# Rescheduling the expert phase: rows placed beside the query and activity blocks, and four heads projected in full

A Trainium2 kernel in raw Bass, reviewed for correctness before it was run.

## The reference

~~~python
import math
import jax, jax.numpy as jnp
from jax import lax
import numpy as np
D_MODEL = 1024
BATCH = 1
SEQ = 512
DEPTH = 1
DEC_BATCH = 8
DEC_SEQ = 1
PAST_LEN = 4096
PAGE_SIZE = 128
H_A = 4
DK_A = 128
DV_A = 128
CONV_W = 4
H_B = 4
DK_B = 128
DV_B = 256
ROPE_BASE = 10000.0
CHUNK = 64
N_KEYS = 128
N_EXPERTS = N_KEYS * N_KEYS
PEER_HEADS = 8
PEER_DQ = 256
PEER_TOPK = 16
PEER_BLOCK = 128
EPS = 1e-6
QA = H_A * DK_A
VA = H_A * DV_A
QB = H_B * DK_B
VB = H_B * DV_B
CONV_CH = 2 * QA + VA
IN_SIZES = (CONV_CH, VA, H_A, H_A, QB, QB, VB, VB, D_MODEL, D_MODEL)
IN_DIM = CONV_CH + VA + 2 * H_A + 2 * QB + 2 * VB + 2 * D_MODEL
kernel_name = "hybrid_deltanet_retention_peer_step"
def rmsnorm(x, g):
    xf = x.astype(jnp.float32)
    y = xf * lax.rsqrt(jnp.mean(xf * xf, axis=-1, keepdims=True) + EPS)
    return (y * g.astype(jnp.float32)).astype(x.dtype)
def l2norm(x):
    xf = x.astype(jnp.float32)
    return xf * lax.rsqrt(jnp.sum(xf * xf, axis=-1, keepdims=True) + EPS)
def split_cols(t, sizes):
    out, o = [], 0
    for s in sizes:
        out.append(t[..., o:o + s])
        o += s
    return out
def chunk_len(L):
    return CHUNK if L % CHUNK == 0 else L
def to_chunks(t, C):
    B, L = t.shape[0], t.shape[1]
    return t.reshape((B, L // C, C) + t.shape[2:]).swapaxes(2, 3)
def from_chunks(o):
    B, N, H, C, D = o.shape
    return o.swapaxes(2, 3).reshape(B, N * C, H, D)
def causal_conv(x, buf, w):
    L = x.shape[1]
    xp = jnp.concatenate([buf.astype(x.dtype), x], axis=1)
    out = xp[:, 0:L] * w[0]
    for i in range(1, CONV_W):
        out = out + xp[:, i:i + L] * w[i]
    return jax.nn.silu(out), xp[:, -(CONV_W - 1):]
def rope(x, pos):
    half = x.shape[-1] // 2
    inv = ROPE_BASE ** (-jnp.arange(half, dtype=jnp.float32) / half)
    ang = pos[:, None] * inv[None, :]
    cos = jnp.cos(ang)[None, :, None, :]
    sin = jnp.sin(ang)[None, :, None, :]
    x1, x2 = x[..., :half], x[..., half:]
    return jnp.concatenate([x1 * cos - x2 * sin, x2 * cos + x1 * sin], axis=-1)
def gated_delta(q, k, v, beta, logd, S0):
    f32 = jnp.float32
    C = chunk_len(q.shape[1])
    q, k, v = (to_chunks(t.astype(f32), C) for t in (q, k, v))
    beta, logd = to_chunks(beta, C), to_chunks(logd, C)
    G = jnp.cumsum(logd, axis=-1)
    tril = jnp.tril(jnp.ones((C, C), bool))
    strict = jnp.tril(jnp.ones((C, C), bool), -1)
    decay_in = jnp.exp(jnp.where(tril, G[..., :, None] - G[..., None, :], -jnp.inf))
    kb = k * beta[..., None]
    Lmat = jnp.where(strict, jnp.einsum('bnhid,bnhjd->bnhij', kb, k) * decay_in, 0.0)
    eye = jnp.eye(C, dtype=f32)
    T = lax.linalg.triangular_solve(Lmat + eye, jnp.broadcast_to(eye, Lmat.shape),
                                    left_side=True, lower=True, unit_diagonal=True)
    u = jnp.einsum('bnhij,bnhje->bnhie', T, v * beta[..., None])
    w = jnp.einsum('bnhij,bnhjd->bnhid', T, kb * jnp.exp(G)[..., None])
    qk = jnp.einsum('bnhid,bnhjd->bnhij', q, k) * decay_in
    qg = q * jnp.exp(G)[..., None]
    kd = k * jnp.exp(G[..., -1:] - G)[..., None]
    gC = jnp.exp(G[..., -1])
    def step(S, xs):
        u_c, w_c, qk_c, qg_c, kd_c, g_c = xs
        v_new = u_c - jnp.einsum('bhcd,bhde->bhce', w_c, S)
        o = jnp.einsum('bhcd,bhde->bhce', qg_c, S) + jnp.einsum('bhij,bhje->bhie', qk_c, v_new)
        S = S * g_c[..., None, None] + jnp.einsum('bhcd,bhce->bhde', kd_c, v_new)
        return S, o
    xs = tuple(jnp.moveaxis(t, 1, 0) for t in (u, w, qk, qg, kd, gC))
    S, o = lax.scan(step, S0.astype(f32), xs)
    return from_chunks(jnp.moveaxis(o, 0, 1)), S
def retention(q, k, v, S0):
    f32 = jnp.float32
    C = chunk_len(q.shape[1])
    q, k, v = (to_chunks(t.astype(f32), C) for t in (q, k, v))
    logg = jnp.log1p(-(2.0 ** (-5.0 - jnp.arange(H_B, dtype=f32))))
    idx = jnp.arange(C, dtype=f32)
    tril = jnp.tril(jnp.ones((C, C), bool))
    D = jnp.exp(jnp.where(tril[None], (idx[:, None] - idx[None, :])[None] * logg[:, None, None], -jnp.inf))
    q_dec = jnp.exp((idx[None, :] + 1.0) * logg[:, None])
    k_dec = jnp.exp((C - 1.0 - idx[None, :]) * logg[:, None])
    gC = jnp.exp(C * logg)
    inner = jnp.einsum('bnhij,bnhje->bnhie', jnp.einsum('bnhid,bnhjd->bnhij', q, k) * D, v)
    qd = q * q_dec[:, :, None]
    kd = k * k_dec[:, :, None]
    def step(S, xs):
        inner_c, qd_c, kd_c, v_c = xs
        o = inner_c + jnp.einsum('bhcd,bhde->bhce', qd_c, S)
        S = S * gC[:, None, None] + jnp.einsum('bhcd,bhce->bhde', kd_c, v_c)
        return S, o
    xs = tuple(jnp.moveaxis(t, 1, 0) for t in (inner, qd, kd, v))
    S, o = lax.scan(step, S0.astype(f32), xs)
    return from_chunks(jnp.moveaxis(o, 0, 1)), S
def token_mixers(xn, conv_buf, s_delta, s_ret, pos, w_in, conv_w, a_log, dt_bias,
                 gn_a, gn_b, w_br_a, w_br_b, w_out):
    f32 = jnp.float32
    B, L, _ = xn.shape
    proj = jnp.einsum('bld,de->ble', xn, w_in)
    qkv_a, gate_a, b_a, a_a, q_b, k_b, v_b, gate_b, sel_a, sel_b = split_cols(proj, IN_SIZES)
    qkv_a, conv_new = causal_conv(qkv_a, conv_buf, conv_w)
    q_a, k_a, v_a = split_cols(qkv_a, (QA, QA, VA))
    q_a = l2norm(q_a.reshape(B, L, H_A, DK_A)) * (DK_A ** -0.5)
    k_a = l2norm(k_a.reshape(B, L, H_A, DK_A))
    v_a = v_a.reshape(B, L, H_A, DV_A)
    beta = jax.nn.sigmoid(b_a.astype(f32))
    logd = -jnp.exp(a_log.astype(f32)) * jax.nn.softplus(a_a.astype(f32) + dt_bias.astype(f32))
    o_a, s_delta_new = gated_delta(q_a, k_a, v_a, beta, logd, s_delta)
    o_a = rmsnorm(o_a, gn_a) * jax.nn.silu(gate_a.reshape(B, L, H_A, DV_A).astype(f32))
    o_a = o_a.reshape(B, L, VA).astype(xn.dtype)
    q_b = rope(q_b.reshape(B, L, H_B, DK_B).astype(f32), pos)
    k_b = rope(k_b.reshape(B, L, H_B, DK_B).astype(f32), pos) * (DK_B ** -0.5)
    v_b = v_b.reshape(B, L, H_B, DV_B)
    o_b, s_ret_new = retention(q_b, k_b, v_b, s_ret)
    o_b = rmsnorm(o_b, gn_b) * jax.nn.silu(gate_b.reshape(B, L, H_B, DV_B).astype(f32))
    o_b = o_b.reshape(B, L, VB).astype(xn.dtype)
    merged = (jax.nn.sigmoid(sel_a) * jnp.einsum('blv,vd->bld', o_a, w_br_a)
              + jax.nn.sigmoid(sel_b) * jnp.einsum('blv,vd->bld', o_b, w_br_b))
    return jnp.einsum('bld,de->ble', merged, w_out), conv_new, s_delta_new, s_ret_new
def peer(h, w_q, keys, u_tab, v_tab):
    T = h.shape[0]
    nblk = -(-T // PEER_BLOCK)
    hp = jnp.pad(h, ((0, nblk * PEER_BLOCK - T), (0, 0))).reshape(nblk, PEER_BLOCK, D_MODEL)
    n_cand = PEER_TOPK * PEER_TOPK
    def block(xb):
        q = jnp.einsum('td,de->te', xb, w_q).reshape(PEER_BLOCK, PEER_HEADS, 2, PEER_DQ // 2)
        s = jnp.einsum('thpd,hpkd->thpk', q, keys).astype(jnp.float32)
        s_top, i_top = lax.top_k(s, PEER_TOPK)
        cand = (s_top[:, :, 0, :, None] + s_top[:, :, 1, None, :]).reshape(PEER_BLOCK, PEER_HEADS, n_cand)
        cand_idx = (i_top[:, :, 0, :, None] * N_KEYS + i_top[:, :, 1, None, :]).reshape(PEER_BLOCK, PEER_HEADS, n_cand)
        best, sel = lax.top_k(cand, PEER_TOPK)
        eidx = jnp.take_along_axis(cand_idx, sel, axis=-1)
        gate = jax.nn.softmax(best, axis=-1)
        act = jax.nn.gelu(jnp.einsum('td,thkd->thk', xb, u_tab[eidx]).astype(jnp.float32), approximate=False)
        coef = (gate * act).astype(xb.dtype)
        return jnp.einsum('thk,thkd->td', coef, v_tab[eidx])
    return lax.map(block, hp).reshape(nblk * PEER_BLOCK, D_MODEL)[:T]
def trunk(x, conv_buf, s_delta, s_ret, pos, layer_w, norm_final):
    (norm_mix, w_in, conv_w, a_log, dt_bias, gn_a, gn_b, w_br_a, w_br_b, w_out,
     norm_ffn, peer_wq, peer_keys, peer_u, peer_v) = layer_w
    B, L, _ = x.shape
    h = x
    convs, deltas, rets = [], [], []
    for l in range(DEPTH):
        m, c_new, sd_new, sr_new = token_mixers(
            rmsnorm(h, norm_mix[l]), conv_buf[l], s_delta[l], s_ret[l], pos,
            w_in[l], conv_w[l], a_log[l], dt_bias[l], gn_a[l], gn_b[l], w_br_a[l], w_br_b[l], w_out[l])
        h = h + m
        f = peer(rmsnorm(h, norm_ffn[l]).reshape(B * L, D_MODEL), peer_wq[l], peer_keys[l], peer_u[l], peer_v[l])
        h = h + f.reshape(B, L, D_MODEL)
        convs.append(c_new)
        deltas.append(sd_new)
        rets.append(sr_new)
    return rmsnorm(h, norm_final), jnp.stack(convs), jnp.stack(deltas), jnp.stack(rets)
def setup_inputs(seed: int = 0) -> dict:
    key = jax.random.key(seed)
    ks = jax.random.split(key, 24)
    def nrm(k, shape, scale):
        return jax.random.normal(k, shape, jnp.float32) * scale
    dt = jnp.exp(jax.random.uniform(ks[9], (DEPTH, H_A), jnp.float32, math.log(1e-3), math.log(1e-1)))
    return {
        "x_prompt": nrm(ks[0], (BATCH, SEQ, D_MODEL), 1.0),
        "x_sample": nrm(ks[1], (DEC_BATCH, DEC_SEQ, D_MODEL), 1.0),
        "state_conv_a": nrm(ks[2], (DEPTH, DEC_BATCH, CONV_W - 1, CONV_CH), 1.0),
        "state_delta": nrm(ks[3], (DEPTH, DEC_BATCH, H_A, DK_A, DV_A), DK_A ** -0.5),
        "state_ret": nrm(ks[4], (DEPTH, DEC_BATCH, H_B, DK_B, DV_B), 0.5),
        "norm_mix": 1.0 + nrm(ks[5], (DEPTH, D_MODEL), 0.02),
        "w_in": nrm(ks[6], (DEPTH, D_MODEL, IN_DIM), D_MODEL ** -0.5),
        "conv_w": nrm(ks[7], (DEPTH, CONV_W, CONV_CH), CONV_W ** -0.5),
        "a_log": jnp.log(jax.random.uniform(ks[8], (DEPTH, H_A), jnp.float32, 1.0, 16.0)),
        "dt_bias": dt + jnp.log(-jnp.expm1(-dt)),
        "gn_a": 1.0 + nrm(ks[10], (DEPTH, DV_A), 0.02),
        "gn_b": 1.0 + nrm(ks[11], (DEPTH, DV_B), 0.02),
        "w_br_a": nrm(ks[12], (DEPTH, VA, D_MODEL), VA ** -0.5),
        "w_br_b": nrm(ks[13], (DEPTH, VB, D_MODEL), VB ** -0.5),
        "w_out": nrm(ks[14], (DEPTH, D_MODEL, D_MODEL), D_MODEL ** -0.5),
        "norm_ffn": 1.0 + nrm(ks[15], (DEPTH, D_MODEL), 0.02),
        "peer_wq": nrm(ks[16], (DEPTH, D_MODEL, PEER_HEADS * PEER_DQ), D_MODEL ** -0.5),
        "peer_keys": nrm(ks[17], (DEPTH, PEER_HEADS, 2, N_KEYS, PEER_DQ // 2), (PEER_DQ // 2) ** -0.5),
        "peer_u": nrm(ks[18], (DEPTH, N_EXPERTS, D_MODEL), D_MODEL ** -0.5),
        "peer_v": nrm(ks[19], (DEPTH, N_EXPERTS, D_MODEL), PEER_HEADS ** -0.5),
        "norm_final": 1.0 + nrm(ks[20], (D_MODEL,), 0.02),
    }
def reference(x_prompt, x_sample, state_conv_a, state_delta, state_ret,
              norm_mix, w_in, conv_w, a_log, dt_bias, gn_a, gn_b, w_br_a, w_br_b, w_out,
              norm_ffn, peer_wq, peer_keys, peer_u, peer_v, norm_final):
    layer_w = (norm_mix, w_in, conv_w, a_log, dt_bias, gn_a, gn_b, w_br_a, w_br_b, w_out,
               norm_ffn, peer_wq, peer_keys, peer_u, peer_v)
    B, L = x_prompt.shape[0], x_prompt.shape[1]
    Bs, Ls = x_sample.shape[0], x_sample.shape[1]
    zero_conv = jnp.zeros((DEPTH, B, CONV_W - 1, CONV_CH), x_prompt.dtype)
    zero_delta = jnp.zeros((DEPTH, B, H_A, DK_A, DV_A), jnp.float32)
    zero_ret = jnp.zeros((DEPTH, B, H_B, DK_B, DV_B), jnp.float32)
    pos_p = jnp.arange(L, dtype=jnp.float32)
    y_prompt, conv_p, delta_p, ret_p = trunk(x_prompt, zero_conv, zero_delta, zero_ret, pos_p, layer_w, norm_final)
    pos_s = PAST_LEN + jnp.arange(Ls, dtype=jnp.float32)
    y_sample, conv_s, delta_s, ret_s = trunk(x_sample, state_conv_a, state_delta, state_ret, pos_s, layer_w, norm_final)
    return (y_prompt, y_sample,
            conv_p.astype(x_prompt.dtype), delta_p.astype(x_prompt.dtype), ret_p.astype(x_prompt.dtype),
            conv_s.astype(state_conv_a.dtype), delta_s.astype(state_delta.dtype), ret_s.astype(state_ret.dtype))
_drawn_inputs = setup_inputs
def setup_inputs(seed=0):
    import zlib
    import numpy as np
    out = dict(_drawn_inputs(seed))
    spreads = {}
    factors = {'gn_a': 30.494, 'gn_b': 33.738, 'norm_final': 25.67, 'norm_ffn': 13.162}
    for name, (base, spread) in spreads.items():
        noise = np.random.default_rng([zlib.crc32(name.encode()), seed]).standard_normal(out[name].shape)
        drawn = base * np.exp(spread * noise) if base else spread * noise
        out[name] = __import__('jax').numpy.asarray(drawn.astype(out[name].dtype))
    for name, factor in factors.items():
        out[name] = (out[name] * factor).astype(out[name].dtype)
    return out
~~~

## The kernel before

This version passed the check below.

Parts that the change does not touch are left out, as marked.

~~~python
import numpy as np
from contextlib import ExitStack
import concourse.bass as bass
from concourse import mybir
F32 = mybir.dt.float32
F32R = mybir.dt.float32r
U32 = mybir.dt.uint32
ALU = mybir.AluOpType
ACT = mybir.ActivationFunctionType
AX = mybir.AxisListType
ds = bass.ds
P = 128
D = 1024
DC = D // P
NP_TOK = 512
NS = 8
T = NP_TOK + NS
HALF = T // 2
NT = 5
ROWS = [P, P, P, P, NS]
H = 4
DK = 128
DV_B = 256
QA = H * DK
CONV_W = 4
CONV_CH = 3 * QA
CT = CONV_CH // P
PAD = CONV_W - 1
VB = H * DV_B
IN_DIM = CONV_CH + QA + 2 * H + 2 * H * DK + 2 * VB + 2 * D
COL_GATE_A = CONV_CH
COL_BA = COL_GATE_A + QA
COL_QK_B = COL_BA + 2 * H
COL_V_B = COL_QK_B + 2 * H * DK
COL_GATE_B = COL_V_B + VB
COL_SEL_A = COL_GATE_B + VB
COL_SEL_B = COL_SEL_A + D
EPS = 1e-6
PAST_LEN = 4096
NK = 128
PH = 8
TOPK = 16
GROUP = 32
STACK = 2 * GROUP + NS
HP = 2 * PH
WCOLS = 256
LEVELS = 7
HK = PH * TOPK
NE = NK * NK
PER_ROW = HK * NS // P
RING = 7
DEEP = 3
AHEAD = 5
BT = NP_TOK - P
WROW = D + BT
VALUE_SLOT = D + 2 * P
VALUES = 10
ROWS_FROM = 8
FULL = 3
QUERY_ROWS = [8 + 9 * n for n in range(2 * (PH - FULL) - 2)]
SPREADS = 6
PARTS_AT = (1, 4, 7, 10)
VECTOR_LAST = 1
COPIES = 64
COPY = NE // COPIES
COPY_FROM = {"proj_a": 0, "cv": 12, "dp": 18, "proj_b": 42, "branches": 53, "w_out": 57}
COPY_CHUNKS = {"proj_a": (2, 8), "proj_b": (4, 8), "branches": (4, 8)}
COPY_BEHIND = {"proj_a": 6, "proj_b": 7, "w_out": 7}
SIDE = 2 * H + 2 * DC
SIDE_BESIDE = {"ba": 2, "cv": 8, "dp": 14}
COPIES_BESIDE = {"cv": (1, 6), "dp": (2, 12)}
FAR = -1e30
LOWEST = -3.0e38
def gammas():
    return 1.0 - 2.0 ** (-5.0 - np.arange(H, dtype=np.float64))
def constants():
    i = np.arange(P)
    j_, i_ = i[:, None], i[None, :]
    eye = np.eye(P, dtype=np.float32)
    upto = (j_ <= i_).astype(np.float32)
    neg = np.where(j_ <= i_, 0.0, FAR).astype(np.float32)
    masks = np.zeros((P, LEVELS, P), np.float32)
    for l in range(LEVELS):
        s = 1 << l
        masks[:, l] = ((j_ // (2 * s) == i_ // (2 * s)) & (i_ % (2 * s) >= s) & (j_ % (2 * s) < s))
    half = DK // 2
    inv = (np.float32(10000.0) ** (-np.arange(half, dtype=np.float32) / np.float32(half))).astype(np.float32)
# ... lines 88 to 126 left out
class Core:
    def __init__(self, nc, ctx):
        self.nc, self.ctx = nc, ctx
    def sb(self, name, shape, dt=F32, ctx=None, side=None):
        return (ctx or self.ctx).enter_context(self.nc.sbuf_tensor(name, shape, dt, side=side))
    def sem(self, name):
        self.sems.append(self.nc.alloc_semaphore(name=name))
# ... lines 134 to 144 left out
def staggered(*stages):
    for s in range(NT + len(stages) - 1):
        for n, stage in enumerate(stages):
            if 0 <= s - n < NT:
                stage(s - n, ROWS[s - n])
# ... lines 150 to 152 left out
def load_constants(k, a):
# ... lines 154 to 176 left out
    with nc.Block() as block:
# ... lines 178 to 192 left out
        def _(dve):
            dve.memset(k.eps[:, :], EPS).then_inc(made, 1)
            dve.wait_ge(loaded, 128)
            fence(dve, dve.tensor_tensor(k.whose8[:, :], k.eye[:, 0:NS], k.eye[:, GROUP:GROUP + NS], ALU.add), made, 2)
            dve.tensor_tensor(k.whose8[:, :], k.whose8[:, :], k.eye[:, 2 * GROUP:STACK], ALU.add).then_inc(made, 1)
            dve.wait_ge(turned, 1)
            dve.tensor_copy(k.vecs[:, :], k.pb[0][:, 0:nvec]).then_inc(made, 1)
# ... lines 200 to 204 left out
def first_norm(k, src, gain, hi, lo, load, extra):
    nc = k.nc
    with ExitStack() as ctx:
# ... lines 208 to 217 left out
        with nc.Block() as block:
            @block.sync
            def _(sp):
# ... lines 221 to 224 left out
                for dst, s in extra:
                    sp.dma_start(dst, s).then_inc(stored, 16)
                sp.wait_ge(stored, 16 * len(extra))
            @block.scalar
            def _(act):
# ... lines 230 to 282 left out
def stream(k, name, jobs, extra=(), first_raw=None, then=None, beside=(), follow_needs=(), late=()):
    nc = k.nc
    PARTS = 4
    with ExitStack() as ctx:
# ... lines 287 to 295 left out
        FREE_RAW, FREE_PS, FREE_W = 2, 2, 2 * NT
# ... lines 297 to 477 left out
class Side:
# ... lines 479 to 498 left out
    def on_sync(self, sp, other_loads=None):
# ... lines 500 to 510 left out
        for b in range(2 if self.halves else 0):
            wait(sp, self.stored[b], 16 * ((len(self.tiles) + 1 - b) // 2))
    def on_gpsimd(self, pool):
        for n in range(len(self.tiles)):
# ... lines 515 to 538 left out
    def on_scalar(self, act, first=0, last=None, open_=True):
# ... lines 540 to 542 left out
        for q in range(first, self.halves if last is None else last):
            self.take(act, q)
    def take(self, act, q):
        n, h = divmod(q, 2)
        act.wait_ge(self.products, q + 1)
# ... lines 548 to 584 left out
def small_projection(k, pre, hi, lo, beta, logd, early):
    nc = k.nc
    n = 2 * H
    with ExitStack() as ctx:
# ... lines 589 to 599 left out
        with nc.Block() as block:
            @block.sync
            def _(sp):
                side.on_sync(sp, lambda: begin(sp, early, early_loaded))
                wait(sp, early_loaded, 16 * len(early))
            @block.gpsimd
            def _(pool):
                side.on_gpsimd(pool)
            @block.vector
            def _(dve):
# ... lines 610 to 618 left out
                for r, ts in parts:
# ... lines 620 to 622 left out
                    own.fence(dve.tensor_tensor(m[0:r, ts, :], m[0:r, ts, :], z[0:r, ts, :], ALU.min))
                    dve.tensor_scalar(z[0:r, ts, :], z[0:r, ts, :], 0.0, None, ALU.max).then_inc(z_done, 1)
                dve.wait_ge(z_done, 2)
                dve.wait_ge(ln_done, 2)
# ... lines 627 to 658 left out
def convolve(k, a, o, pre, k_tok, v_tok, st):
# ... lines 660 to 662 left out
    with ExitStack() as ctx:
# ... lines 664 to 678 left out
        FIRST = side.halves
        AHEAD = 2
# ... lines 681 to 796 left out
def delta_solve(k, pre, k_tok, v_tok, beta, logd, masks, kept):
    nc = k.nc
    NCH = 4
    KEYS_AT = range(2 * NCH, 3 * NCH)
    with ExitStack() as ctx:
        LT, X, XT, QK, kbg, gC = kept
        B = k.sb("B", [P, 2, H, P], F32, ctx)
        Y = k.sb("Y", [P, 2, H, P], F32, ctx)
        dec = k.sb("dec", [P, H, P], F32, ctx)
        eg = k.sb("eg", [P, 2, H, P], F32, ctx)
        G = k.sb("G", [P, NCH, H], F32, ctx)
# ... lines 808 to 819 left out
        with nc.Block() as block:
# ... lines 821 to 927 left out
            def _(dve):
# ... lines 929 to 934 left out
                for t in range(NCH):
                    dve.wait_ge(eg_done, t + 1)
                    own.fence(dve.tensor_tensor(dec[:, :, :], g_bank(t), head_bc(G[:, t, :], P, P), ALU.subtract))
                    dve.tensor_tensor(dec[:, :, :], dec[:, :, :], k.neg.unsqueeze(1).to_broadcast([P, H, P]),
                                      ALU.add).then_inc(dec_in, 1)
                    dve.tensor_tensor(kdg[:, t, :], g_bank(t)[:, :, P - 1], G[:, t, :], ALU.subtract)
                    dve.tensor_copy(gC[:, t, :], eg[:, t % 2, :, P - 1])
# ... lines 942 to 988 left out
class StateUpdate:
# ... lines 990 to 1001 left out
    def on_tensor(self, pe, n):
        b, u = divmod(n, self.units)
        pe.wait_ge(self.masked, b + 1)
        wait(pe, self.updated, n - len(self.banks) + 1)
        for j in range(self.per_bank):
            h = u * self.per_bank + j
# ... lines 1008 to 1040 left out
def delta_finish(k, a, o, pre, k_tok, v_tok, beta, logd, gate, kept, hi, lo, early):
    nc = k.nc
    NCH, BH, ROW_Q = 4, NS * H, 32
    LT, X, XT, QK, kbg, gC = kept
    with ExitStack() as ctx:
# ... lines 1046 to 1074 left out
        with nc.Block() as block:
            @block.sync
            def _(sp):
# ... lines 1078 to 1084 left out
                sp.wait_ge(stored, 16)
                wait(sp, early_loaded, 16 * len(early))
            @block.gpsimd
            def _(pool):
# ... lines 1089 to 1168 left out
            def _(dve):
# ... lines 1170 to 1182 left out
                def sample_step():
# ... lines 1184 to 1190 left out
                    own.fence(dve.tensor_tensor(heads(qs), heads(qs), head_bc(eg[:, :], NS, P), ALU.mult))
                    dve.tensor_tensor(sample_v[0:NS, :], qs, t1, ALU.add).then_inc(sample_out, 1)
                def scale(t):
                    r = ROWS[t]
# ... lines 1195 to 1306 left out
def retention(k, a, o, qk_b, v_b, kb_tok, S_sample, key_rows, value_rows, gate, hi, lo, early):
    nc = k.nc
    NCH = 4
    ORDER = [NCH, *range(NCH)]
    with ExitStack() as ctx:
        A = k.sb("rp_A", [P, 2, H, P], F32, ctx)
        qd = k.sb("rp_qd", [P, 2, H, P], F32, ctx)
        S = k.sb("rp_S", [P, H, DV_B], F32, ctx)
# ... lines 1315 to 1324 left out
        KEY_BANKS = (2, 3, 4, 2)
# ... lines 1326 to 1338 left out
        with nc.Block() as block:
            @block.sync
            def _(sp):
# ... lines 1342 to 1345 left out
                sp.wait_ge(stored, 16)
                wait(sp, early_loaded, 16 * len(early))
            @block.gpsimd
            def _(pool):
# ... lines 1350 to 1413 left out
            def _(dve):
# ... lines 1415 to 1465 left out
                for t in range(NCH):
# ... lines 1467 to 1473 left out
                    for h in range(H):
                        if t:
                            ins = dve.scalar_tensor_tensor(S[:, h, :], S[:, h, :], float(gC[h]), s_ps(h), ALU.mult, ALU.add)
                        else:
                            ins = dve.tensor_copy(S[:, h, :], s_ps(h))
# ... lines 1479 to 1524 left out
def residual(h_tok, x_tok):
    def follow(own, q):
        chunk, t = divmod(q, NT)
        h, x = (v[0:ROWS[t], t, chunk * WCOLS:(chunk + 1) * WCOLS] for v in (h_tok, x_tok))
        own.fence(own.eng.tensor_tensor(h, h, x, ALU.add))
    return follow
def merge_b(sa, sb_, bb, hi, lo):
    def follow(own, c):
        dve = own.eng
        own.fence(dve.tensor_tensor(sb_[:, c, :], sb_[:, c, :], bb[:, c, :], ALU.mult))
        own.fence(dve.tensor_tensor(sa[:, c, :], sa[:, c, :], sb_[:, c, :], ALU.add))
        own.fence(dve.tensor_copy(hi[:, c, :], sa[:, c, :]))
        own.fence(dve.tensor_tensor(lo[:, c, :], sa[:, c, :], hi[:, c, :].bitcast(F32), ALU.subtract))
    return follow
@phase
def experts(k, a, o, x_hi, x_lo, x_first, h_store, again, q, keys, keysT, h_tok, gains_row, h_out, uv_row):
    nc = k.nc
    TILES = NT - 1
    UNITS = TILES * PH
    SAMPLE = UNITS
    SLOTS = TILES * HK + PER_ROW
    PAIRS = HK + PER_ROW
    LAST = TILES - 1
    order = [*range(HK), *range(HK * TILES, SLOTS), *range(HK, HK * TILES)]
    tiles = [0, TILES, *range(1, TILES)]
    ends = [p + 1 for p, n in enumerate(order) if p + 1 == SLOTS or order[p + 1] // HK != n // HK]
    add_at = {ends[j] + 3: j for j in range(1, NT - 1)}
    turns = [*range(PH), SAMPLE, *range(PH, UNITS)]
    place = {x: j for j, x in enumerate(turns)}
    blocks, later = expert_blocks()
    B = len(blocks)
    all_blocks = blocks + later
    query_at = {PAIRS + m: B + 2 + n for n, m in enumerate(QUERY_ROWS)}
    rests = {HK + PER_ROW + 4 * m + 3 for m in range((SLOTS - PAIRS) // 4)}
    late = {PAIRS + m for m in range(12)} | {ends[3] + m for m in range(12)}
    more = {PAIRS + m for m in range(12, QUERY_ROWS[-1] + 9) if m % TOPK in (5, 13)}
    by_vector = {*range(HK), *(rests - late), *more, *range(SLOTS - VECTOR_LAST, SLOTS)}
    rows_upto = lambda p, kind: sum((m in by_vector) == kind for m in range(p))
    on_tensor, on_vector = ([rows_upto(p, kind) for p in range(SLOTS + 1)] for kind in (False, True))
    retrieve_at, scores_at, weight_at, normalise_at = unit_schedule(SAMPLE)
    with ExitStack() as ctx:
        sb = lambda n, s, dt=F32: k.sb("ex_" + n, s, dt, ctx)
        w_raw = [sb(f"w_raw{b}", [P, DC, P]) for b in range(DEEP)]
        w_hi, w_lo = ([sb(f"{n}{b}", [P, DC, P], F32R) for b in range(DEEP)] for n in ("w_hi", "w_lo"))
        z_rows = sb("z_rows", [P, DEEP, BT])
        q_s = sb("q_s", [P, HP, PH * NS])
        spread = q_s[:, :, :].rearrange("p a b -> p (a b)")[:, 0:SPREADS * P].rearrange("p (n c) -> p n c", c=P)
        rest = sb("rest", [P, 2, NK])
        top, top_f, top_i = sb("top", [P, 2, TOPK]), sb("top_f", [P, 2, TOPK]), sb("top_i", [P, 2, TOPK], U32)
        cand, hot = sb("cand", [P, TOPK, TOPK]), sb("hot", [P, 2, TOPK, TOPK])
        sel, pick = sb("sel", [P, TOPK], U32), sb("pick", [P, 2, TOPK], U32)
        res = sb("res", [P, 2, TOPK])
        best = sb("best", [P, UNITS + 1, TOPK])
        gate = k.ret[:, SLOTS:SLOTS + (UNITS + 1) * TOPK].rearrange("p (u k) -> p u k", k=TOPK)
        shift, tot = sb("shift", [P, UNITS + 1]), sb("tot", [P, UNITS + 1])
        eidx = sb("eidx", [P, UNITS + 1, TOPK], U32)
        eidx_s, gate_s = sb("eidx_s", [P, PER_ROW], U32), sb("gate_s", [P, PER_ROW])
        x_rep, gain = [sb("x_rep", [P, D])[:, :]] * 2
        coef = k.ret[:, 0:SLOTS]
        fin, ms, unused = sb("fin", [P, 2, D]), sb("ms", [P, NT]), sb("unused", [P, 1])
# ... lines 1585 to 1610 left out
        def rows(u):
            return P if u < SAMPLE else PH * NS
        def gate_of(n):
            return gate[:, n // TOPK, n % TOPK:n % TOPK + 1] if n < TILES * HK else gate_s[:, n % HK:n % HK + 1]
        def by_dve(i):
            return i not in (2, 3, 4)
# ... lines 1617 to 1621 left out
        def multiplied(eng, i):
            kind, n = all_blocks[i]
            if kind == "z":
                eng.wait_ge(z_mm, n + 1)
            elif kind == "first":
                eng.wait_ge(q_mm, n + 1)
            else:
# ... lines 1629 to 1639 left out
        def value_at(b):
            first = PAIRS % RING * 2 * D
            upto = (RING * 2 * D - first) // VALUE_SLOT
            return first + b * VALUE_SLOT if b < upto else (b - upto) * VALUE_SLOT
        def value_slot(p):
            at, n = value_at((p - PAIRS) % VALUES), order[p]
            before, after = (P, 0) if n // HK == 1 else (0, P * (n // HK - 1))
            z = at if n // HK == 1 else at + D + P * (n // HK - 2)
# ... lines 1648 to 1650 left out
        with nc.Block() as block:
            @block.sync
            def _(sp):
# ... lines 1654 to 1683 left out
                for i, (kind, n) in enumerate(blocks):
# ... lines 1685 to 1698 left out
                    if i == 126:
                        sp.wait_ge(sample_out, 16 * 2 * PH)
                        sp.dma_start(eidx_s[:, :], again["eidx"]).then_inc(sample_in, 16)
                        sp.dma_start(gate_s[:, :], again["gate"]).then_inc(sample_in, 16)
# ... lines 1703 to 1707 left out
                store(blocks[-1][1])
                sp.wait_ge(dotted, PAIRS)
                sp.dma_start(gain, a["norm_final"].unsqueeze(0).to_broadcast([P, D])).then_inc(gain_loaded, 16)
                result(0)
# ... lines 1712 to 1719 left out
            def _(pool):
# ... lines 1721 to 1737 left out
                def gather_value(p):
# ... lines 1739 to 1750 left out
                    pool.indirect_dma_start(value_slot(p)[0], None, k.value_rows,
                                            bass.IndirectOffsetOnAxis(ap=eidx[:, u, n % TOPK:n % TOPK + 1], axis=0),
                                            element_offset=0 if n // HK == 1 else P).then_inc(value_loaded[b], 16)
                for i in (2, 3, 4):
                    lower(pool, i)
# ... lines 1756 to 1760 left out
                for b in range(DEEP):
                    pool.wait_ge(z_stored[b], 32 * len(range(b, NE // P, DEEP)))
                for p in range(PAIRS, SLOTS):
                    gather_value(p)
            @block.tensor
            def _(pe):
                def queries(i, kind, n):
                    lowered(pe, i)
                    if kind != "rest":
# ... lines 1770 to 1781 left out
                def scores(u):
                    j, r = place[u], rows(u)
                    t, h = divmod(u, PH)
                    wait(pe, s_free, j - 1)
                    for p in range(2):
# ... lines 1787 to 1794 left out
                        else:
                            pe.wait_ge(q_done, HP)
                            for h in range(PH):
                                ins = pe.matmul(out, q_s[:, 2 * h + p, :], keysT[:, 2 * h + p, :],
                                                start=(h == 0), stop=(h == PH - 1))
                    ins.then_inc(s_mm, 1)
                def add_row(p):
                    t = order[p] // HK
                    r, j = ROWS[t], tiles.index(t)
                    begins = ends[j - 1]
# ... lines 1805 to 1808 left out
                    if first and j == 2:
                        pe.wait_ge(z_made, NE // P)
                    if p < PAIRS:
                        pe.wait_ge(pair_loaded[p % RING], 16 * (p // RING + 1))
                        pe.wait_ge(spread_done, on_tensor[p + 1])
                        v = uv_row[:, p % RING, D:2 * D]
                    else:
                        m = p - PAIRS
                        pe.wait_ge(value_loaded[m % VALUES], 16 * (m // VALUES + 1))
                        pe.wait_ge(diagonal, on_tensor[p + 1] - PER_ROW)
# ... lines 1819 to 1833 left out
                                           x_of(t)[0:r, c * P:(c + 1) * P], k.eye[0:r, 0:r])
                    ins.then_inc(x_turned, 1)
                turn_keys(0)
                turn_tile(0)
                for g in range(1, HP // 4):
                    turn_keys(g)
                turn_tile(1)
                pe.wait_ge(lo_done, 1)
                pe.wait_ge(keys_done, 1)
                for n in range(2):
                    lowered(pe, n)
                    ins = mm3(pe, k.pb[4][:, n * P:(n + 1) * P], DC, lambda x, c: x[:, c, :], w_hi[n], w_lo[n],
                              lambda x, c: x[:, c, 0:P], x_hi, x_lo)
                ins.then_inc(first_q, 1)
                turn_tile(2)
                pe.wait_ge(keys_done, HP // 4)
                scores(0)
                turn_tile(3)
                turn_tile(4)
                pe.wait_ge(lo_done, NT)
                for i, (kind, n) in enumerate(blocks):
                    if kind == "z":
                        activities(i, n)
                    else:
                        queries(i, kind, n)
                    if i in scores_at:
                        scores(scores_at[i])
                    if HK <= i - ROWS_FROM - 1 < PAIRS:
                        add_row(i - ROWS_FROM - 1)
                for p in range(B - ROWS_FROM - 1, PAIRS):
                    add_row(p)
                scores(PH + 2)
                for n, (kind, block) in enumerate(later[0:2]):
                    queries(B + n, kind, block)
                for p in range(PAIRS, SLOTS):
                    u, i = divmod(order[p], TOPK)
                    if p in query_at:
                        queries(query_at[p], *all_blocks[query_at[p]])
                    if p not in by_vector:
                        add_row(p)
                    if i == TOPK - 2 and u + 3 < UNITS:
                        scores(u + 3)
            @block.scalar
            def _(act):
                def upper(i):
                    b = i % DEEP
                    act.wait_ge(w_loaded[b], 16 * (i // DEEP + 1))
                    if i >= DEEP:
                        multiplied(act, i - DEEP)
                    act.activation(w_hi[b][:, :, :], w_raw[b][:, :, :], ACT.Copy).then_inc(rounded, 1)
                def take(kind, n):
                    if kind != "rest":
                        act.wait_ge(q_mm, n + 1)
                        act.activation(q_s[:, n, n // 2 * NS:(n // 2 + 1) * NS], k.pb[4][:, P:P + NS], ACT.Copy)
                        act.activation(q[:, n, 0:P], k.pb[4][:, 0:P], ACT.Copy).then_inc(q_done, 1)
                    if kind != "first":
                        act.wait_ge(rest_mm, n + 1)
                        act.activation(q[:, n, P:NP_TOK], k.pb[5][:, 0:BT], ACT.Copy).then_inc(rest_done, 1)
                def activate(b):
                    act.wait_ge(z_mm, b + 1)
                    wait(act, z_stored[b % DEEP], 32 * (b // DEEP))
                    act.activation(z_rows[:, b % DEEP, :], k.pb[b % 2][:, 0:BT], ACT.Gelu).then_inc(z_made, 1)
                def weight(u):
                    r = rows(u)
                    act.wait_ge(idx_ready, place[u] + 1)
                    act.activation(gate[0:r, u, :], best[0:r, u, :], ACT.Exp, bias=shift[0:r, u:u + 1],
                                   accum_out=tot[0:r, u:u + 1]).then_inc(expd, 1)
                def row(p):
                    n = order[p]
                    c = coef[:, n:n + 1]
                    act.wait_ge(dotted, p + 1)
                    fence(act, act.activation(c, c, ACT.Gelu), weighed, 2 * p + 1)
                    if n < HK:
                        act.wait_ge(gated, place[n // TOPK] + 1)
                    else:
                        act.wait_ge(sample_in, 32)
                    fence(act, act.activation(c, c, ACT.Copy, scale=gate_of(n)), weighed, 2 * p + 2)
                    if n >= HK:
                        wait(act, v_done, on_tensor[p] - SPREADS + 1)
                        act.activation(spread[:, on_tensor[p] % SPREADS, 0:NS], k.whose, ACT.Copy,
# ... lines 1914 to 1935 left out
                square(0)
                square(1)
                keys_out(0)
                upper(0)
                upper_x(0)
                upper(1)
                for g in range(1, HP // 4):
                    keys_out(g)
                square(2)
                upper_x(1)
                square(3)
                square(4)
                act.wait_ge(first_q, 1)
                act.activation(q[:, 0:2, 0:P], k.pb[4][:, 0:2 * P].rearrange("p (n t) -> p n t", n=2),
                               ACT.Copy).then_inc(first_taken, 1)
                upper_x(2)
                upper(2)
                upper_x(3)
                upper_x(4)
                act.wait_ge(cleared, 1)
                for i, (kind, n) in enumerate(blocks):
                    if i and blocks[i - 1][0] == "z":
                        activate(blocks[i - 1][1])
                    elif i:
                        take(*blocks[i - 1])
                    if i:
                        upper(i + 2)
                    if 0 <= i - ROWS_FROM < PAIRS:
                        row(i - ROWS_FROM)
                    if i in weight_at:
                        weight(weight_at[i])
                activate(NE // P - 1)
                for p in range(B - ROWS_FROM, PAIRS):
                    row(p)
                root(0)
                take(*later[0])
                root(1)
                take(*later[1])
                for p in range(PAIRS, SLOTS):
                    u, i = divmod(order[p], TOPK)
                    if p + 6 in query_at:
                        upper(query_at[p + 6])
                    if p - 2 in query_at:
                        take(*all_blocks[query_at[p - 2]])
                    if i == 13 and u + 2 < UNITS:
                        weight(u + 2)
                    if p - 1 in add_at and add_at[p - 1] > 1:
                        root(add_at[p - 1])
                act.activation(unused[:, :], k.eps[:, :], ACT.Sqrt)
                root(NT - 1)
            @block.vector
            def _(dve):
                own = Own(dve, own_s)
                two = range(2)
                eights = (slice(0, 8), slice(8, 16))
                def scored(u):
                    return score_bank(place[u])[0:rows(u), :].rearrange("p (n c) -> p n c", n=2)
                def axes_first(u):
                    r, ps = rows(u), scored(u)
                    dve.wait_ge(s_mm, place[u] + 1)
                    for p in two:
                        ins = dve.max(top[0:r, p, eights[0]], ps[:, p, :])
                    own.fence(ins)
                    for p in two:
                        dve.max_index(top_i[0:r, p, eights[0]], top[0:r, p, eights[0]], ps[:, p, :])
# ... lines 2001 to 2003 left out
                def axes_second(u):
                    r = rows(u)
                    for p in two:
                        ins = dve.max(top[0:r, p, eights[1]], rest[0:r, p, :])
                    own.fence(ins)
                    for p in two:
# ... lines 2010 to 2012 left out
                    own.fence(dve.tensor_tensor(cand[0:r, :, :], top[0:r, 0, :].unsqueeze(2).to_broadcast([r, TOPK, TOPK]),
                                                top[0:r, 1, :].unsqueeze(1).to_broadcast([r, TOPK, TOPK]), ALU.add))
                def pairs(u):
                    r, b = rows(u), best[0:rows(u), u, :]
                    flat_cand = cand[0:r, :, :].rearrange("p a b -> p (a b)")
                    own.fence(dve.max(b[:, eights[0]], flat_cand))
                    dve.max_index(sel[0:r, eights[0]], b[:, eights[0]], flat_cand)
                    dve.tensor_scalar(shift[0:r, u:u + 1], b[:, 0:1], -1.0, None, ALU.mult)
                    own.fence(dve.match_replace(flat_cand, b[:, eights[0]], flat_cand, LOWEST))
                    own.fence(dve.max(b[:, eights[1]], flat_cand))
                    own.fence(dve.max_index(sel[0:r, eights[1]], b[:, eights[1]], flat_cand))
                def experts_of(u):
# ... lines 2025 to 2030 left out
                    own.fence(dve.tensor_tensor(hot[0:r, :, :, :], hot[0:r, :, :, :],
                                                top_f[0:r, :, :].unsqueeze(2).to_broadcast(all_), ALU.mult))
                    own.fence(dve.tensor_reduce(res[0:r, :, :], hot[0:r, :, :, :], AX.X, ALU.add))
                    fence(dve, dve.scalar_tensor_tensor(eidx[0:r, u, :], res[0:r, 0, :], float(NK), res[0:r, 1, :],
                                                        ALU.mult, ALU.add), idx_ready, place[u] + 1)
                def retrieve(u, part=None):
                    for n, step in enumerate((axes_first, axes_second, pairs, experts_of)):
                        if part is None or part == n:
                            step(u)
                def dot(p):
                    n = order[p]
                    if p == HK:
                        dve.wait_ge(x_in, 16 * NS)
                    dve.wait_ge(pair_loaded[p % RING], 16 * (p // RING + 1))
                    u = uv_row[:, p % RING, 0:D]
                    x = x_first[:, :] if n < HK else x_rep
                    dve.tensor_tensor_reduce(u, u, x, 1.0, 0.0, ALU.mult, ALU.add, coef[:, n:n + 1]).then_inc(dotted, 1)
                def add_vector(p):
                    n = order[p]
                    j = tiles.index(n // HK)
                    dve.wait_ge(h_loaded[j % 2], 16 * (j // 2 + 1))
                    wait(dve, vector_done, on_vector[p])
                    if p < PAIRS:
                        dve.wait_ge(weighed, 2 * p + 2)
                        v = uv_row[:, p % RING, D:2 * D]
                    else:
                        v = value_slot(p)[1]
                    dve.scalar_tensor_tensor(fin[:, j % 2, :], v, coef[:, n:n + 1], fin[:, j % 2, :],
                                             ALU.mult, ALU.add).then_inc(vector_done, 1)
                def picked(p):
                    n, m = order[p], p - PAIRS
                    z = value_slot(p)[2]
                    dve.wait_ge(gated, place[n // TOPK] + 1)
                    dve.wait_ge(value_loaded[m % VALUES], 16 * (m // VALUES + 1))
                    if p in by_vector:
                        own.fence(dve.tensor_tensor_reduce(z, z, k.eye, gate_of(n), 0.0, ALU.mult, ALU.add, coef[:, n:n + 1]))
                    else:
                        wait(dve, v_done, on_tensor[p] - SPREADS + 1)
                        dve.scalar_tensor_tensor(spread[:, on_tensor[p] % SPREADS, :], z, gate_of(n), k.eye,
                                                 ALU.mult, ALU.mult).then_inc(diagonal, 1)
                def normalise(u):
# ... lines 2072 to 2074 left out
                    dve.tensor_scalar(gate[0:r, u, :], gate[0:r, u, :], tot[0:r, u:u + 1], None, ALU.mult).then_inc(gated, 1)
                def add(j):
                    r = ROWS[tiles[j]]
                    last = ends[j] - (VECTOR_LAST if j == NT - 1 else 0)
# ... lines 2079 to 2084 left out
                    x = fin[0:r, j % 2, :].rearrange("p (n c) -> p n c", n=2)
                    ins = dve.tensor_tensor(x, x, k.pv[j % 2][0:r, :, :], ALU.add)
                    if j == NT - 1:
                        own.fence(ins)
                        for p in range(SLOTS - VECTOR_LAST, SLOTS):
                            add_vector(p)
                        dve.wait_ge(vector_done, on_vector[SLOTS])
                        dve.sem_inc(summed, 1)
# ... lines 2093 to 2102 left out
                    r = ROWS[t]
                    dve.wait_ge(norm_rooted, t + 1)
                    own.fence(dve.reciprocal(norm_ms[0:r, t:t + 1], norm_ms[0:r, t:t + 1]))
                    dve.scalar_tensor_tensor(x_of(t)[0:r, :], h_tok[0:r, t, :], norm_ms[0:r, t:t + 1], gains_row[0:r, :],
                                             ALU.mult, ALU.mult).then_inc(x_made, 1)
                def lower_x(t):
                    dve.wait_ge(hi_done, t + 1)
                    dve.tensor_tensor(x_lo[:, :, tile(t)], x_ps(t), x_hi[:, :, tile(t)].bitcast(F32),
                                      ALU.subtract).then_inc(lo_done, 1)
                dve.memset(norm_ms[:, :], 0.0).then_inc(norm_cleared, 1)
                dve.memset(ms[:, :], 1.0)
                dve.memset(tot[:, :], 1.0)
                dve.memset(q_s[:, :, :], 0.0).then_inc(cleared, 1)
                make_x(0)
                make_x(1)
                lower(dve, 0)
                lower_x(0)
                lower(dve, 1)
                make_x(2)
                lower_x(1)
                make_x(3)
                make_x(4)
                lower_x(2)
                lower_x(3)
                lower_x(4)
                retrieve(0)
                for i in range(B):
                    p = i - ROWS_FROM
                    if 0 <= p < PAIRS:
                        dot(p)
                    if i + 2 >= 5:
                        lower(dve, i + 2)
                    if 0 < p <= HK:
                        add_vector(p - 1)
                    if p == HK:
                        add(0)
                    if i in retrieve_at:
                        retrieve(*retrieve_at[i])
                    if i in normalise_at:
                        normalise(normalise_at[i])
                for p in range(B - ROWS_FROM, PAIRS):
                    dot(p)
                scale(0)
                normalise(PH + 1)
                for p in range(PAIRS, SLOTS):
                    u, i = divmod(order[p], TOPK)
                    if p + 4 in query_at:
                        lower(dve, query_at[p + 4])
                    picked(p)
                    if p - 1 in by_vector and p - 1 >= PAIRS:
                        add_vector(p - 1)
                    if i in PARTS_AT and u + 2 < UNITS:
                        retrieve(u + 2, PARTS_AT.index(i))
                    if i == 15 and u + 2 < UNITS:
                        normalise(u + 2)
                    if p in add_at:
                        add(add_at[p])
                    if p - 4 in add_at:
                        scale(add_at[p - 4])
                add(NT - 1)
                scale(NT - 1)
def program(nc, a, o, h_store, side_dram, again, value_rows):
    w_in = a["w_in"][0]
    with ExitStack() as whole:
        k = Core(nc, whole)
        k.pv = [whole.enter_context(nc.psum_tensor(f"ps{n}", [P, 2, 512], F32)) for n in range(4)]
        k.pb = [k.pv[n // 2][:, n % 2, :] for n in range(8)]
        norm2 = ExitStack()
        load_constants(k, a)
        x_hi, x_lo = k.sb("x_hi", [P, DC, T], F32R), k.sb("x_lo", [P, DC, T], F32R)
        k.value_rows, k.peer_uv = value_rows, a["peer_uv"][0]
        k.values_copied = nc.alloc_semaphore(name="values_copied")
# ... lines 2175 to 2180 left out
        with ExitStack() as mixers:
            raw0 = k.sb("first_raw", [P, DC, WCOLS], F32, mixers)
            with ExitStack() as branches:
# ... lines 2184 to 2205 left out
                with ExitStack() as c:
# ... lines 2207 to 2212 left out
                    stream(k, "proj_b", [
                        Job(columns(w_in, COL_V_B, VB), 2, False, x_hi, x_lo, to_tokens(v_b, VB)),
                        Job(columns(w_in, COL_GATE_B, VB), 2, False, x_hi, x_lo, to_tokens(gate_b, VB), ACT.Silu)],
                        beside=rotations(qk_b, rope, rot),
                        extra=[(qk_b[:, :, :], side_dram[:, 0:2 * H, :]),
                               (rope[:, :, :], a["c_rope"].rearrange("p (n t) -> p n t", n=2)),
# ... lines 2219 to 2252 left out
INPUTS = ("x_prompt", "x_sample", "state_conv_a", "state_delta", "state_ret", "norm_mix", "w_in", "conv_w",
          "a_log", "dt_bias", "gn_a", "gn_b", "w_br_a", "w_br_b", "w_out", "norm_ffn", "peer_wq", "peer_keys",
          "norm_final")
PAIRED = ("peer_u", "peer_v")
OUTPUTS = {
# ... lines 2258 to 2261 left out
def build(nc, shapes):
    a = {n: nc.dram_tensor("in_" + n, s, F32, kind="ExternalInput").ap() for n, s in shapes.items()}
    o = {n: nc.dram_tensor("out_" + n, s, F32, kind="ExternalOutput").ap() for n, s in OUTPUTS.items()}
    side_dram = nc.dram_tensor("side", (P, SIDE, T), F32, kind="Internal").ap()
    again = {n: nc.dram_tensor("again_" + n, s, dt, kind="Internal").ap()
             for n, s, dt in (("x", (NS, D), F32), ("eidx", (P, PER_ROW), U32), ("gate", (P, PER_ROW), F32))}
    h_store = nc.dram_tensor("h_store", (T, D), F32, kind="Internal").ap()
    value_rows = nc.dram_tensor("value_rows", (NE, WROW), F32, kind="Internal").ap()
# ... lines 2270 to 2283 left out
~~~

## The change

The change thins out the expert rows that run beside the 144 weight blocks. Rows start two blocks earlier and skip every sixteenth block; rows that no longer fit run after the block loop. Four heads instead of three get their full query projection inside the loop. The eight remaining "rest" projections are then all spread over the later rows, and none is computed between the two phases.

~~~diff
--- before.py
+++ after.py
@@ -54,11 +54,11 @@
 BT = NP_TOK - P
 WROW = D + BT
 VALUE_SLOT = D + 2 * P
 VALUES = 10
-ROWS_FROM = 8
-FULL = 3
-QUERY_ROWS = [8 + 9 * n for n in range(2 * (PH - FULL) - 2)]
+ROWS_FROM = 6
+FULL = 4
+QUERY_ROWS = [8 + 9 * n for n in range(2 * (PH - FULL))]
 SPREADS = 6
 PARTS_AT = (1, 4, 7, 10)
 VECTOR_LAST = 1
 COPIES = 64
@@ -1553,9 +1553,11 @@
     place = {x: j for j, x in enumerate(turns)}
     blocks, later = expert_blocks()
     B = len(blocks)
     all_blocks = blocks + later
-    query_at = {PAIRS + m: B + 2 + n for n, m in enumerate(QUERY_ROWS)}
+    row_at = dict(zip((i for i in range(ROWS_FROM, B) if i % TOPK), range(PAIRS)))
+    beside = len(row_at)
+    query_at = {PAIRS + m: B + n for n, m in enumerate(QUERY_ROWS)}
     rests = {HK + PER_ROW + 4 * m + 3 for m in range((SLOTS - PAIRS) // 4)}
     late = {PAIRS + m for m in range(12)} | {ends[3] + m for m in range(12)}
     more = {PAIRS + m for m in range(12, QUERY_ROWS[-1] + 9) if m % TOPK in (5, 13)}
     by_vector = {*range(HK), *(rests - late), *more, *range(SLOTS - VECTOR_LAST, SLOTS)}
@@ -1857,15 +1859,13 @@
                     else:
                         queries(i, kind, n)
                     if i in scores_at:
                         scores(scores_at[i])
-                    if HK <= i - ROWS_FROM - 1 < PAIRS:
-                        add_row(i - ROWS_FROM - 1)
-                for p in range(B - ROWS_FROM - 1, PAIRS):
+                    if row_at.get(i, 0) > HK:
+                        add_row(row_at[i] - 1)
+                for p in range(max(HK, beside - 1), PAIRS):
                     add_row(p)
                 scores(PH + 2)
-                for n, (kind, block) in enumerate(later[0:2]):
-                    queries(B + n, kind, block)
                 for p in range(PAIRS, SLOTS):
                     u, i = divmod(order[p], TOPK)
                     if p in query_at:
                         queries(query_at[p], *all_blocks[query_at[p]])
@@ -1959,19 +1959,17 @@
                     elif i:
                         take(*blocks[i - 1])
                     if i:
                         upper(i + 2)
-                    if 0 <= i - ROWS_FROM < PAIRS:
-                        row(i - ROWS_FROM)
+                    if i in row_at:
+                        row(row_at[i])
                     if i in weight_at:
                         weight(weight_at[i])
                 activate(NE // P - 1)
-                for p in range(B - ROWS_FROM, PAIRS):
+                for p in range(beside, PAIRS):
                     row(p)
                 root(0)
-                take(*later[0])
                 root(1)
-                take(*later[1])
                 for p in range(PAIRS, SLOTS):
                     u, i = divmod(order[p], TOPK)
                     if p + 6 in query_at:
                         upper(query_at[p + 6])
@@ -2126,10 +2124,10 @@
                 lower_x(3)
                 lower_x(4)
                 retrieve(0)
                 for i in range(B):
-                    p = i - ROWS_FROM
-                    if 0 <= p < PAIRS:
+                    p = row_at.get(i, -1)
+                    if p >= 0:
                         dot(p)
                     if i + 2 >= 5:
                         lower(dve, i + 2)
                     if 0 < p <= HK:
@@ -2139,10 +2137,14 @@
                     if i in retrieve_at:
                         retrieve(*retrieve_at[i])
                     if i in normalise_at:
                         normalise(normalise_at[i])
-                for p in range(B - ROWS_FROM, PAIRS):
+                for p in range(beside, PAIRS):
                     dot(p)
+                    if p <= HK:
+                        add_vector(p - 1)
+                    if p == HK:
+                        add(0)
                 scale(0)
                 normalise(PH + 1)
                 for p in range(PAIRS, SLOTS):
                     u, i = divmod(order[p], TOPK)
~~~

## The check

The check is the build for the chip, then a run in the instruction-level simulator with its race detector on. The run must end, and the outputs must be finite and agree with the reference within bounds. The ways it can end:

A. it passes
B. a data race: two accesses to the same memory (SBUF, PSUM or DRAM) that nothing orders, a PSUM bank conflict among them
C. a semaphore race: a wait that different increments can meet, or an increment or clear that is not ordered with a wait and can change what the wait sees
D. deadlock or hang: instructions wait on each other for ever, whether the build finds the cycle, the simulator stops, or the run times out
E. NaN or inf turns up in an output or on the way
F. wrong values: finite, but they differ from the reference by more than the check allows
G. a read of memory that was never written or still holds another tile's data, or an access out of bounds
H. the build refuses the kernel: no space, an operand or instruction that the hardware rules do not allow, or a check of the builder such as low-precision accumulation
I. the chip stops the program with an error

## The review, before the run

The numbers below assume the hidden `expert_blocks()` gives 16 query and 128 z blocks, so B = 144. It should also give `later` 2·(PH−FULL) entries: 10 before, 8 after. PAIRS is 136.

**Row placement.** Blocks 6..143 hold 138 indices, 8 of them multiples of 16, so `beside` = 130.
- Rows 0..129 run in the loop and rows 130..135 after it, on ACT and DVE alike.
- Row 128 falls at i=142, where DVE does `add_vector(127)` and `add(0)`. The tail guards `p <= HK` do not repeat them.
- PE does `add_row(128)` at i=143, then `range(max(128, 129), 136)`. Each row runs once.

**Lead of retrieval.** Unit u now starts at block 6+17u (6, 23, 40, …, 125; before 8+16u). Only units 0 and 1 start earlier. `unit_schedule` is hidden, so a small deadlock risk stays there. The wait at `i == 126` is unchanged, and sample rows now start later (142).

**Late queries.** QUERY_ROWS is still 8, 17, …, 71. `scores(11)` at m=14 needs head 3, now full. Head 4 is needed at m=30 and its blocks sit at m=8 and 17. Head 7 is needed at m=78 and its blocks sit at 62 and 71. The order of `rest_mm` and `rest_done` holds.

**Weight ring w_raw / w_hi / w_lo (DEEP = 3).** This deserves the least trust. The block loops are unchanged. ACT runs `upper(i + 2)` and DVE runs `lower(dve, i + 2)` up to i=143, so both already prepare blocks 144 and 145.

The old code consumed these with `queries(B + n, kind, block)` between the phases and started `query_at` at `B + 2 + n`. The new code starts at `B + n` without shortening either loop.

In the tail, `upper(query_at[p + 6])` therefore calls `upper(144)` again at m=2 and `upper(145)` at m=11. `lower(dve, query_at[p + 4])` repeats them at m=4 and m=13. `upper` has no guard, and this double preparation does not depend on the value of B.

What orders the second pass:
- The second `upper(144)` waits only for `w_loaded[0]` ≥ 784 and for block 141. Both were met in the loop. It rewrites `w_hi[0]` from `w_raw[0]`.
- The second `lower(144)` presumably waits for `rounded` ≥ 145. The loop already left 146, so it does not wait for the second `upper(144)`. DVE reads `w_hi[0]` while ACT may be writing it. The two are close in time: ACT comes out of `root(1)`, which should follow DVE's `add(1)` at m=3, and DVE lowers at m=4. The Trainium skill's "Trainium Architecture — The Big Picture" says engines are ordered only by semaphores, and none stands here.
- The load of block 147 goes into `w_raw[0]`. Its natural release is the first lowering of 144, so the DMA write is also unordered with ACT's second read.
- PE at m=8 passes `lowered(pe, 144)` on the first count. Nothing ties its read of `w_hi[0]` to ACT's second write.

From there the counts run ahead. `rounded` reaches 147 at the second `upper(144)`, which is the value `lower(146)` would wait for. The lowering count likewise reaches block 146's value early. That would release the load of 149 over `w_raw[2]` before `upper(146)` at m=20. Values would be wrong too, but the unordered accesses come first. Extra increments do not starve a wait, so this fault does not hang.

**Checked and sound.**
- `x_rep` shared with `gain`: SP still waits for `dotted` ≥ PAIRS.
- `spread` over `q_s`: all sixteen query blocks are taken, and the sample scored, before row 128.
- `query_at` ends at index 151, inside 152 blocks.
- No tile, dtype or PSUM bank assignment changes.

A 4%, B 79%, C 3%, D 6%, E 1%, F 5%, G 1%, H 1%, I 0%.

Forecast: B.

## The result

The version failed with a data race.

~~~text
RaceCondition: Single-core race (core 0)
WRITE(ex_w_hi0) without proper synchronization with prior op READ(ex_w_hi0) which is DVE instruction #1429, but this WRITE is only synchronized with DVE instructions through #1428.
Prior Instruction I-20010 : DVE TensorTensor wait:S[ex_rounded]>=145 out=[dt.float32r@ex_w_lo0_set:[[1024, 128], [1, 1024]]] in=[dt.float32@ex_w_raw0_set:[[1024, 128], [1, 1024]], dt.float32@ex_w_hi0_set:[[1024, 128], [1, 1024]]] op=AluOpType.subtract  update:S[ex_split_v]++1
Current Instruction I-18298 : ACT Activation wait:S[ex_z_mm]>=126 out=[dt.float32r@ex_w_hi0_set:[[1024, 128], [1, 1024]]] in=[dt.float32@ex_w_raw0_set:[[1024, 128], [1, 1024]], 0, 1, 0] func=ActivationFunctionType.Copy  update:S[ex_rounded]++1
~~~

## The repair

A later version passed the same check. Against the failing version:

~~~diff
--- before.py
+++ after.py
@@ -1965,19 +1965,19 @@
                     if i in weight_at:
                         weight(weight_at[i])
                 activate(NE // P - 1)
                 for p in range(beside, PAIRS):
                     row(p)
                 root(0)
                 root(1)
                 for p in range(PAIRS, SLOTS):
                     u, i = divmod(order[p], TOPK)
-                    if p + 6 in query_at:
+                    if query_at.get(p + 6, 0) >= B + 2:
                         upper(query_at[p + 6])
                     if p - 2 in query_at:
                         take(*all_blocks[query_at[p - 2]])
                     if i == 13 and u + 2 < UNITS:
                         weight(u + 2)
                     if p - 1 in add_at and add_at[p - 1] > 1:
                         root(add_at[p - 1])
                 act.activation(unused[:, :], k.eps[:, :], ACT.Sqrt)
                 root(NT - 1)
@@ -2142,19 +2142,19 @@
                     dot(p)
                     if p <= HK:
                         add_vector(p - 1)
                     if p == HK:
                         add(0)
                 scale(0)
                 normalise(PH + 1)
                 for p in range(PAIRS, SLOTS):
                     u, i = divmod(order[p], TOPK)
-                    if p + 4 in query_at:
+                    if query_at.get(p + 4, 0) >= B + 2:
                         lower(dve, query_at[p + 4])
                     picked(p)
                     if p - 1 in by_vector and p - 1 >= PAIRS:
                         add_vector(p - 1)
                     if i in PARTS_AT and u + 2 < UNITS:
                         retrieve(u + 2, PARTS_AT.index(i))
                     if i == 15 and u + 2 < UNITS:
                         normalise(u + 2)
                     if p in add_at:
~~~

## Which parts matter

Each of these was run through the same check:

- only the part of the repair at lines 1974 to 1974 (from `if p + 6 in query_at:`) of the failing version: failed with a data race ("RaceCondition: Single-core race (core 0) / WRITE(ex_w_raw1) without proper synchronization with prior op READ(ex_w_raw1) which is DVE instruction #1459, but this WRITE is only synchronized with DVE instructions through #1447. The current op is SDMA packets on HWDGE queue of SP (qSPDynamicHW) engines 0,1,2,3,4,5,6,7,8,9,10,11,12,13,14,15 (#624 on engine 0). / Prior Instruction I-20077 : DVE TensorTensor wait:S[ex_rounded]>=146 out=[dt.float32r@ex_w_lo1_set:[[1024, 128], [1, 1024]]] in=[dt.float32@ex_w_raw1_set:[[1024, 128], [1, 1024]], dt.float32@ex_w_hi1")
- only the part of the repair at lines 2151 to 2151 (from `if p + 4 in query_at:`) of the failing version: failed with a data race ("RaceCondition: Single-core race (core 0) / READ(ex_w_hi0) without proper synchronization with prior op WRITE(ex_w_hi0) which is Activation instruction #1053, but this READ is only synchronized with Activation instructions through #1050. / Prior Instruction I-18298 : ACT Activation wait:S[ex_z_mm]>=126 out=[dt.float32r@ex_w_hi0_set:[[1024, 128], [1, 1024]]] in=[dt.float32@ex_w_raw0_set:[[1024, 128], [1, 1024]], 0, 1, 0] func=ActivationFunctionType.Copy  update:S[ex_rounded]++1")

## Why

**The fault.** Two weight blocks are prepared twice, because one end of a hand-over moved and the other did not.

- The block loops still run ahead of use: `upper(i + 2)` on ACT and `lower(dve, i + 2)` on DVE, up to the last i. They therefore prepare blocks B and B + 1.
- Before the change, PE used those two with `queries(B + n, kind, block)`, and `query_at` began at `B + 2 + n`.
- The change deletes those two calls and writes `query_at = {PAIRS + m: B + n for n, m in enumerate(QUERY_ROWS)}`.
- The tail's `if p + 6 in query_at:` and `if p + 4 in query_at:` now also match B and B + 1.

**How the message comes about.** The message fits B = 144. `upper(144)` waits for block 141 and names `S[ex_z_mm]>=126`, so 141 is z block 125, after 16 query blocks. `lower(144)` names `S[ex_rounded]>=145`. 144 % 3 = 0 gives `ex_w_hi0`.

With m = p − PAIRS, the first two `QUERY_ROWS` are 8 and 17. ACT repeats `upper(144)` at m = 2 and `upper(145)` at m = 11. DVE repeats `lower(dve, 144)` at m = 4 and `lower(dve, 145)` at m = 13. Every wait in the second pass was already met by the first pass.

`ends[1]` is 136, so `add(1)` runs at m = 3. DVE's next instruction is the second lowering of 144, at the top of m = 4. ACT reaches its second `upper(144)` just after `root(1)`.

If `root(1)` waits for the end of `add(1)` (its body is left out), ACT is ordered through exactly the instruction before that lowering. This is the message: synchronised through #1428, conflict with #1429. The DVE subtract reads `ex_w_hi0`, the ACT copy writes it, and no semaphore joins them.

**The repair.** Both guards become `>= B + 2`, so blocks 144 and 145 are prepared only by the loop. `ex_rounded` and `ex_split_v` again advance at most once per block. That is a cure: the redundant accesses are gone, not hidden behind a wait.

The runs of parts show both guards are needed.
- With only the ACT guard, the second lowering of 145 (`S[ex_rounded]>=146`) still reads `ex_w_raw1`, and an SP load writes it unordered.
- With only the DVE guard, the same ACT write I-18298 is left unordered with a later read of `ex_w_hi0`. The reader is not printed; PE's matmuls of block 144 at m = 8 are the likely one.

**No part in it.** `row_at`, `beside`, `ROWS_FROM`, `FULL`, the sync loads, `take` and the tail's `add_vector`/`add(0)` are the same in the repaired version, which passed.

**Not settled.** The evidence does not say which block that SP load carried, or whether values were already wrong when the checker stopped. Shortening the block loops by two preparations instead, and leaving the tail guards alone, is not run.

## On a chip

It could do harm: `upper(144)` rewrites `w_hi[0]` with the same values only while `w_raw[0]` still holds block 144, and the extra increments let `lower(146)`, whose wait by the pattern of the messages is `ex_rounded` ≥ 147, run before `upper(146)`. The Trainium skill's "Trainium Architecture — The Big Picture" says the engines run in parallel and are ordered only by semaphores, so wrong weights could reach the queries without any error. That rests on the code and that page; no run above shows wrong values.

## The review in hindsight

The review was right, and the step that decided it was comparing both ends of the hand-over: "The new code starts at `B + n` without shortening either loop." It then placed the repeats by trip (m = 2 and 11 on ACT, m = 4 and 13 on DVE) and argued, for block 144, that the waits were already met.

It also named the reported pair, DVE reading `w_hi[0]` against ACT writing it, and why the two lie close together around `root(1)` and `add(1)`. The guess of B = 144, made with `expert_blocks()` left out, fits the `>=126` and `>=145` in the message.

Its further pairs are only partly confirmed. The single-guard runs show a raw buffer overwritten by an SP load, on slot 1 and not the slot 0 it named, and a later read of `w_hi[0]` whose reader is not printed. Its claims of wrong values and of `lower(146)` released early were not exercised by any run. No real flaw stands against it.

## What to carry to other kernels

When a software pipeline runs ahead by k items, the loop's end leaves k items prepared; if their consumers move into a later loop, either that loop must start preparing k items later or the first must stop k items sooner. List every item index prepared by every loop on each engine and require each to appear once. A repeated preparation passes its waits on the old counts, so it may be unordered with the other engines, and it pushes the counters ahead for the items that follow. Fix every engine that repeats it: here each guard alone still left a race.
